# Hybrid transformer block: windowed attention, gated linear attention, convolutional gated feed-forward

A Trainium2 kernel in Tile, and a series of changes to it. Each change is traced through the code, then its result is given.

The kernel walks a list of weight chunks: each is loaded by DMA, split into a high and a low float32r part, and multiplied on TensorE in three products by `mm3` or `fo_mm`. Attention and the gated linear recurrence run as Python generators that `tick` advances between matmuls, so their instructions fall among the projections. A prologue under `in_order` scales `x` by the norm gain, transposes it into `hT`, computes the row scales `r_col`, and fills `zk` from the first two weight chunks through `kvg`. PSUM tiles share the tag `ps` with eight slots, and temporary SBUF tiles share slots by size class. Matmuls and transposes are kept in program order, `in_order` chains each engine's instructions in the prologue, and tracked data dependencies supply the rest.

## The inputs

The reference program's inputs, by name, type and shape:

~~~text
x: float32 [1, 512, 1024]
ln_mix_g: float32 [1, 1024]
w_in: float32 [1, 1024, 5904]
q_norm_g: float32 [1, 64]
k_norm_g: float32 [1, 64]
sinks: float32 [1, 8]
w_gk_up: float32 [1, 16, 512]
b_gk: float32 [1, 512]
gla_norm_g: float32 [1, 256]
w_branch_a: float32 [1, 512, 1024]
w_branch_b: float32 [1, 1024, 1024]
w_out: float32 [1, 1024, 1024]
ln_ffn_g: float32 [1, 1024]
w_ffn_in: float32 [1, 1024, 5632]
conv_w: float32 [1, 3, 2816]
conv_b: float32 [1, 2816]
w_ffn_out: float32 [1, 2816, 1024]
~~~

## The kernel

This version passes the check below.

~~~python
from contextlib import ExitStack, contextmanager
import concourse.bass as bass
import concourse.tile as tile
from concourse import mybir
from concourse.masks import make_identity
from concourse._compat import with_exitstack
F32 = mybir.dt.float32
F32R = mybir.dt.float32r
U32 = mybir.dt.uint32
AF = mybir.ActivationFunctionType
ALU = mybir.AluOpType
AX = mybir.AxisListType.X
P = 128
S = 512
D = 1024
NB = S // P
KT = D // P
HQ, HKV, DH = 8, 2, 64
HB, DK, DV = 4, 128, 256
RANK = 16
FF = 2816
NF = FF // P
EPS = 1e-6
O_QA, O_KA, O_QB, O_KB, O_VB, O_RB, O_GK, O_GA, O_GB = 0, 512, 768, 1280, 1792, 2816, 3840, 3856, 4880
STAGES = (32, 8, 2, 1)
NEG = -1.0e30
WARM = 8
@with_exitstack
def hybrid_trunk(ctx: ExitStack, tc: tile.TileContext, x, ln_mix_g, w_in, q_norm_g, k_norm_g, sinks, w_gk_up,
                 b_gk, gla_norm_g, w_branch_a, w_branch_b, w_out, ln_ffn_g, w_ffn_in, conv_w, conv_b, w_ffn_out,
                 out):
    nc = tc.nc
    x, out = x[0], out[0]
    w_in, w_a, w_b, w_o, w_fi, w_fo = (w[0] for w in (w_in, w_branch_a, w_branch_b, w_out, w_ffn_in, w_ffn_out))
    const = ctx.enter_context(tc.tile_pool(name="const", bufs=1))
    wpool = ctx.enter_context(tc.tile_pool(name="wpool", bufs=1))
    apool = ctx.enter_context(tc.tile_pool(name="apool", bufs=1))
    tpool = ctx.enter_context(tc.tile_pool(name="tpool", bufs=1))
    psum = ctx.enter_context(tc.tile_pool(name="psum", bufs=1, space=bass.MemoryType.PSUM))
    uid = [0]
    def nm(s):
        uid[0] += 1
        return f"{s}_{uid[0]}"
    def ctile(shape, name, dt=F32):
        return const.tile(shape, dt, tag=name, name=name)
    def slot(name, dt=F32):
        return apool.tile([P, 2048], dt, tag="slot", name=nm(name), bufs=10)
    def tmp(shape, name, dt=F32):
        n = 1
        for d in shape[1:]:
            n *= d
        tag, size, bufs = ("t0", 16, 12) if n <= 16 else ("t2", 514, 8) if n <= 514 else ("t4", 1040, 3)
        t = tpool.tile([P, size], dt, tag=tag, name=nm(name), bufs=bufs)[0:shape[0], 0:n]
        if len(shape) == 4:
            return t.rearrange("p (a b c) -> p a b c", a=shape[1], b=shape[2])
        return v3(t, shape[1]) if len(shape) == 3 else t
    def bank(name="ps"):
        return psum.tile([P, 512], F32, tag="ps", name=nm(name), bufs=8)
    def v3(ap, a):
        return ap.rearrange("p (a b) -> p a b", a=a)
    def order(ins):
        return tc.keep_in_program_order(ins)
    def matmul(ps, lhsT, rhs, start, stop):
        order(nc.tensor.matmul(ps, lhsT, rhs, start=start, stop=stop))
    def transpose(ps, src, idn):
        order(nc.tensor.transpose(ps, src, idn))
    @contextmanager
    def in_order():
        traced = nc.cur_bb.bb.instructions
        first = len(traced)
        yield
        prev = {}
        for ins in traced[first:]:
            if ins.engine in prev:
                tc.add_manual_dep(ins, prev[ins.engine], mybir.DependencyInfo(
                    mybir.DependencyClass.NoSync, mybir.DependencyReason.DATA), reason="in_order")
            prev[ins.engine] = ins.name
    clock, streams, done, last = [0.0], [], set(), {}
    def step(s):
        try:
            s[0] = clock[0] + next(s[1])
        except StopIteration:
            streams.remove(s)
    def tick(us):
        clock[0] += us
        for s in list(streams):
            if s[0] <= clock[0]:
                step(s)
    def spawn(gen):
        streams.append([clock[0], gen])
        return streams[-1]
    def drain(s):
        while s in streams:
            step(s)
    xs = [slot("x01"), slot("x23")]
    xt = [v3(xs[b // 2], 2)[:, b % 2, :] for b in range(NB)]
    nc.sync.dma_start(xt[0], x[0:P, :])
    mix_rows, mix_row = tmp([KT, P], "mix_rows"), tmp([1, D], "mix_row")
    nc.sync.dma_start(mix_rows, ln_mix_g[0].rearrange("(k p) -> k p", p=P))
    nc.sync.dma_start(mix_row, ln_mix_g)
    ident = ctile([P, P], "ident")
    make_identity(nc, ident)
    neghalf = ctile([P, 16], "neghalf")
    nc.vector.memset(neghalf, -0.5)
    ones = tmp([1, P], "ones")
    nc.vector.memset(ones, 1.0)
    nc.scalar.activation(tmp([P, 16], "table"), neghalf, AF.Square)
    ps = bank("warm")
    for _ in range(WARM):
        matmul(ps[:, 0:P], ident, ident, True, True)
    mix_g = ctile([P, KT], "mix_g")
    r_col, r_row = ctile([P, NB], "r_col"), ctile([P, S], "r_row")
    ps = bank()
    transpose(ps[:, 0:KT], mix_rows[0:KT, 0:P], ident[0:KT, 0:KT])
    nc.vector.tensor_copy(mix_g, ps[:, 0:KT])
    R_CW, R_CB, R_BG, R_GN, R_Q, R_K, NR = 0, 66, 88, 92, 94, 95, 96
    prm = ctile([P, NR], "prm")
    sink = ctile([P, HQ], "sink")
    mask = {}
    def load_params():
        rows = tmp([P, P], "prm_rows")
        nc.sync.dma_start(rows[R_CW:R_CB, :], conv_w[0].rearrange("w (j p) -> (w j) p", p=P))
        nc.sync.dma_start(rows[R_CB:R_BG, :], conv_b[0].rearrange("(j p) -> j p", p=P))
        nc.sync.dma_start(rows[R_BG:R_GN, :], b_gk[0].rearrange("(j p) -> j p", p=P))
        nc.sync.dma_start(rows[R_GN:R_Q, :], gla_norm_g[0].rearrange("(j p) -> j p", p=P))
        for i in range(2):
            nc.sync.dma_start(rows[R_Q:R_K, i * DH:(i + 1) * DH], q_norm_g)
            nc.sync.dma_start(rows[R_K:NR, i * DH:(i + 1) * DH], k_norm_g)
        nc.sync.dma_start(sink, sinks.broadcast_to([P, HQ]))
        return rows
    def params(rows):
        ps = bank()
        transpose(ps[:, 0:NR], rows[0:NR, :], ident[0:NR, 0:NR])
        nc.vector.tensor_copy(prm, ps[:, 0:NR])
        nc.vector.tensor_scalar_mul(prm[:, R_Q:R_K], prm[:, R_Q:R_K], DH ** -0.5)
    def make_masks():
        low = ctile([P, P], "low")
        nc.gpsimd.memset(low, 1.0)
        nc.gpsimd.affine_select(out=low, in_=low, compare_op=ALU.is_ge, fill=0.0, base=0, pattern=[[-1, P]],
                                channel_multiplier=1)
        upp = ctile([P, P], "upp")
        nc.gpsimd.memset(upp, 1.0)
        nc.gpsimd.affine_select(out=upp, in_=upp, compare_op=ALU.is_ge, fill=0.0, base=0, pattern=[[1, P]],
                                channel_multiplier=-1)
        slow = ctile([P, P], "slow")
        nc.gpsimd.memset(slow, 1.0)
        nc.gpsimd.affine_select(out=slow, in_=slow, compare_op=ALU.is_ge, fill=0.0, base=-1, pattern=[[-1, P]],
                                channel_multiplier=1)
        for L in STAGES:
            per = 4 if L > 1 else 2
            ng = P // (per * L)
            m = ctile([P, per - 1, ng], f"smask{L}")
            nc.gpsimd.memset(m, 1.0)
            for j in range(per - 1):
                nc.gpsimd.affine_select(out=m[:, j, :], in_=m[:, j, :], compare_op=ALU.is_ge, fill=0.0, base=-j * L,
                                        pattern=[[-per * L, ng]], channel_multiplier=1)
                nc.gpsimd.affine_select(out=m[:, j, :], in_=m[:, j, :], compare_op=ALU.is_ge, fill=0.0,
                                        base=(j + 1) * L - 1, pattern=[[per * L, ng]], channel_multiplier=-1)
            mask[L] = m
        mask.update(low=low, upp=upp, slow=slow)
    units, chunks = [], []
    def unit(loads, shape):
        units.append((loads, shape, []))
        return len(units) - 1
    def chunk(u, sl, shape, mm):
        chunks.append((u, sl, shape, mm))
    loaded = {}
    def load(u):
        if u in loaded or u >= len(units):
            return
        loads, shape, _ = units[u]
        n = shape[0] * shape[1]
        t = wpool.tile([P, 2048], F32, tag="raw", name=nm("raw"), bufs=3)[:, :n]
        t = t.rearrange("p (a b) -> p a b", a=shape[0])
        for dst, src in loads:
            nc.sync.dma_start(t[:, :, dst[0]:dst[1]], src)
        loaded[u] = t
    split, o1 = {}, []
    def do_split(i):
        if i not in split and i < len(chunks):
            run(split_steps(i))
    def split_steps(i):
        u, sl, shape, _ = chunks[i]
        for uu in range(u, u + 3 if i > 1 else 2):
            load(uu)
        n = shape[0] * shape[1]
        src = loaded[u][:, sl[0], sl[1]]
        if i in o1:
            t = slot("wo1", F32R)
            h, l = t[:, 0:n], t[:, D:D + n]
        else:
            h = wpool.tile([P, 1088], F32R, tag="wh", name=nm("wh"), bufs=4)[:, :n]
            l = wpool.tile([P, 1088], F32R, tag="wl", name=nm("wl"), bufs=4)[:, :n]
        split[i] = h, l = [t.rearrange("p (a b) -> p a b", a=shape[0]) for t in (h, l)]
        half = shape[0] // 2 if i < 2 else shape[0]
        for k in range(0, shape[0], half):
            k = slice(k, k + half)
            nc.scalar.copy(h[:, k], src[:, k])
            nc.vector.tensor_sub(l[:, k], src[:, k], h[:, k].bitcast(F32))
            yield
    def mm3(ps, lh, ll, rh, rl, first, last):
        matmul(ps, lh, rh, first, False)
        matmul(ps, lh, rl, False, False)
        matmul(ps, ll, rh, False, last)
    def rstd(ss, n, scale, name, r=None):
        t = tmp([P, n], name + "_v")
        nc.vector.tensor_scalar(t, ss, scale, EPS, ALU.mult, ALU.add)
        r = tmp([P, n], name + "_r") if r is None else r
        nc.gpsimd.tensor_tensor(r, t, neghalf[:, 0:n], ALU.pow)
        return r
    def act_pair(tag):
        h = apool.tile([P, KT, S], F32R, tag=tag + "h", name=nm(tag + "h"), bufs=1)
        l = apool.tile([P, KT, S], F32R, tag=tag + "l", name=nm(tag + "l"), bufs=1)
        return h, l
    def norm(src, gain, out):
        ss = tmp([P, 1], "nss")
        nc.scalar.activation(out, src, AF.Square, accum_out=ss)
        r = rstd(ss, 1, 1.0 / D, "n")
        nc.vector.scalar_tensor_tensor(out, src, r, gain, ALU.mult, ALU.mult)
    def mix_steps(b):
        tok = slice(b * P, (b + 1) * P)
        H, L = (t[:, :, tok] for t in hT)
        pss = []
        for half in range(2):
            w = slice(half * 512, (half + 1) * 512)
            if b > 0:
                nc.vector.tensor_tensor(xg[b % 2][:, w], xt[b][:, w], mix_g_rows[half], ALU.mult)
                yield
            pss.append(bank())
            for i in range(4):
                c = slice((4 * half + i) * P, (4 * half + i + 1) * P)
                transpose(pss[half][:, i * P:(i + 1) * P], (xg[b % 2] if b else xt[b])[:, c], ident)
            yield
        for half in range(2):
            if b > 0:
                ks = slice(4 * half, 4 * half + 4)
                nc.scalar.copy(H[:, ks, :], v3(pss[half], 4))
                nc.vector.tensor_sub(L[:, ks, :], v3(pss[half], 4), H[:, ks, :].bitcast(F32))
            else:
                for i in range(4):
                    k = 4 * half + i
                    ps, g = pss[half][:, i * P:(i + 1) * P], mix_g[:, k:k + 1]
                    nc.scalar.mul(H[:, k, :], ps, g)
                    nc.vector.scalar_tensor_tensor(L[:, k, :], ps, g, H[:, k, :].bitcast(F32), ALU.mult, ALU.subtract)
            yield
    def mix_norm(b):
        ss = tmp([P, 1], "nss")
        nc.scalar.activation(tmp([P, D], "t4a"), xt[b], AF.Square, accum_out=ss)
        rstd(ss, 1, 1.0 / D, "n", r_col[:, b:b + 1])
    def transpose_steps(h, H, L, b):
        pss = [bank() for _ in range(2)]
        dst = [(slice(None), slice(4 * half, 4 * half + 4), slice(b * P, (b + 1) * P)) for half in range(2)]
        for half, ps in enumerate(pss):
            for i in range(4):
                k = 4 * half + i
                transpose(ps[:, i * P:(i + 1) * P], h[:, k * P:(k + 1) * P], ident)
        yield
        for d, ps in zip(dst, pss):
            nc.scalar.copy(H[d], v3(ps, 4))
            yield
        for d, ps in zip(dst, pss):
            nc.vector.tensor_sub(L[d], v3(ps, 4), H[d].bitcast(F32))
            yield
    def run(steps):
        for _ in steps:
            pass
    hT = act_pair("act")
    st = {}
    def tok_major(act, key, ncols, kts, first, last, evac):
        def mm(i):
            H, L = act()
            if first:
                st[key] = [bank() for _ in range(NB)]
            wh, wl = split[i]
            for j, k in enumerate(kts):
                for b in range(NB):
                    sl = (slice(None), k, slice(b * P, (b + 1) * P))
                    f, l_ = first and j == 0, last and j == len(kts) - 1
                    ps = st[key][b][:, 0:ncols]
                    mm3(ps, H[sl], L[sl], wh[:, j, :], wl[:, j, :], f, l_)
                    if l_:
                        evac(b, ps)
                    tick(3 * ncols / 2400)
            if last:
                done.add(key)
        return mm
    def col_major(act, kt, evac, ncol=1, toks=None):
        def mm(i):
            H, L = act()
            wh, wl = split[i]
            for c in range(ncol):
                ps = bank()
                for t0, t1 in toks or ((0, S),):
                    for k in range(kt):
                        w = slice(c * P, (c + 1) * P)
                        mm3(ps[:, t0:t1], wh[:, k, w], wl[:, k, w], H[:, k, t0:t1], L[:, k, t0:t1], k == 0,
                            k == kt - 1)
                        if k == kt - 1 and t1 == S:
                            evac(c, ps)
                        tick(3 * (t1 - t0) / 2400)
        return mm
    def win(c0, c1, k0=0, k1=KT, w=w_in):
        return w.rearrange("(k p) c -> p k c", p=P)[:, k0:k1, c0:c1]
    act_h = lambda: hT
    zk = slot("zk")[:, 0:NB * 272].rearrange("p (a b) -> p a b", a=NB)
    for u2 in range(2):
        u = unit([((0, 256), win(O_KA, O_QB, 4 * u2, 4 * u2 + 4)),
                  ((256, 272), win(O_GK, O_GA, 4 * u2, 4 * u2 + 4))], (4, 272))
        chunk(u, (slice(0, 4), slice(0, 272)), (4, 272), None)
    def kvg(b, half):
        ps = st["kvg", b] if half else bank()[:, 0:272]
        st["kvg", b] = ps
        wh, wl = split[half]
        for k in range(4):
            sl = (slice(None), 4 * half + k, slice(b * P, (b + 1) * P))
            mm3(ps, hT[0][sl], hT[1][sl], wh[:, k, :], wl[:, k, :], half + k == 0, half + k == 4)
        if half:
            nc.vector.tensor_scalar_mul(zk[:, b, :], ps, r_col[:, b:b + 1])
    def tok_group(act, key, w, c0, evac):
        for u2 in range(2):
            u = unit([((0, 512), win(c0, c0 + 512, 4 * u2, 4 * u2 + 4, w))], (4, 512))
            for c in range(2):
                k0 = 4 * u2 + 2 * c
                chunk(u, (slice(2 * c, 2 * c + 2), slice(0, 512)), (2, 512),
                      tok_major(act, key, 512, (k0, k0 + 1), k0 == 0, k0 == 6, evac))
    def col_group(act, w, c0, ntile, evac):
        for j in range(0, ntile, 2):
            u = unit([((0, 256), win(c0 + j * P, c0 + (j + 2) * P, 0, KT, w))], (KT, 256))
            for c in range(2):
                chunk(u, (slice(0, KT), slice(c * P, (c + 1) * P)), (KT, P),
                      col_major(act, KT, lambda _, ps, j=j + c: evac(j, ps)))
    zqs = []
    def zq(b):
        if not zqs:
            zqs.append(v3(slot("zq"), NB))
        return zqs[0][:, b, :]
    tok_group(act_h, "qa", w_in, O_QA, lambda b, ps: nc.scalar.mul(zq(b), ps, r_col[:, b:b + 1]))
    qk = []
    def qk_evac(which):
        def f(j, ps):
            if not qk:
                qk.extend(v3(slot("qk"), 2 * HB) for _ in range(2))
            for pair in range(2):
                o, t = qk[pair][:, HB * which + j, :], slice(256 * pair, 256 * pair + 256)
                if which == 0:
                    nc.vector.scalar_tensor_tensor(o, ps[:, t], DK ** -0.5, r_row[:, t], ALU.mult, ALU.mult)
                else:
                    nc.vector.tensor_tensor(o, ps[:, t], r_row[:, t], ALU.mult)
        return f
    col_group(act_h, w_in, O_QB, HB, qk_evac(0))
    col_group(act_h, w_in, O_KB, HB, qk_evac(1))
    vb_s = []
    def vb(b):
        if not vb_s:
            vb_s.extend((slot("vb01"), slot("vb23")))
        return v3(vb_s[b // 2], 2)[:, b % 2, :]
    for half in range(2):
        tok_group(act_h, f"vb{half}", w_in, O_VB + 512 * half,
                  lambda b, ps, half=half: nc.scalar.mul(vb(b)[:, half * 512:(half + 1) * 512], ps, r_col[:, b:b + 1]))
    gates = {}
    def gate(which, j):
        key = (which, j // 4)
        if key not in gates:
            gates[key] = v3(slot(f"gate{which}"), 4)
        return gates[key][:, j % 4, :]
    def gate_evac(which):
        def f(j, ps):
            nc.vector.tensor_tensor(gate(which, j), ps, r_row, ALU.mult)
        return f
    col_group(act_h, w_in, O_GA, KT, gate_evac("a"))
    yaT, ybT, mT, h2T = [], [], [], []
    n_a = len(chunks)
    for j in range(0, KT, 4):
        u = unit([((0, 512), win(j * P, (j + 4) * P, 0, 4, w_a))], (4, 512))
        for c in range(2):
            def evac_a(c2, ps, j=j + 2 * c):
                g = gate("a", j + c2)
                nc.vector.tensor_tensor(g, ps, g, ALU.mult)
            chunk(u, (slice(0, 4), slice(c * 256, (c + 1) * 256)), (4, 256), col_major(lambda: yaT, 4, evac_a, 2))
    col_group(act_h, w_in, O_GB, KT, gate_evac("b"))
    n_rb0 = len(chunks)
    def rb_evac(half):
        def f(b, ps):
            y = vb(b)[:, half * 512:(half + 1) * 512]
            s = tmp([P, 512], "t2a")
            r = r_col[:, b:b + 1]
            nc.scalar.activation(s, ps, AF.Sigmoid, scale=r)
            nc.vector.scalar_tensor_tensor(s, ps, r, s, ALU.mult, ALU.mult)
            nc.vector.tensor_tensor(y, y, s, ALU.mult)
        return f
    for half in range(2):
        tok_group(act_h, f"rb{half}", w_in, O_RB + 512 * half, rb_evac(half))
    n_rb = len(chunks)
    class Halves:
        def __init__(self, pair):
            self.pair = pair
        def __getitem__(self, sl):
            p, k, t = sl
            return self.pair[k // 4][p, k % 4, t]
    def evac_b(j, ps):
        if not mT:
            for n in ("mh", "ml"):
                mT.append([v3(slot(n, F32R), 4) for _ in range(2)])
        H, L = (m[j // 4][:, j % 4, :] for m in mT)
        g = gate("b", j)
        nc.vector.tensor_tensor(g, ps, g, ALU.mult)
        nc.vector.tensor_tensor(g, g, gate("a", j), ALU.add)
        nc.scalar.copy(H, g)
        nc.vector.tensor_sub(L, g, H.bitcast(F32))
    def branch_first(i):
        if i < n_rb + 3:
            return
        pss = [bank() for _ in range(4)]
        for half in range(2):
            if half:
                drain(busy["yb"])
            H, L = ybT[half]
            for c, ps in enumerate(pss):
                wh, wl = split[n_rb + c]
                for k in range(4):
                    kk = 4 * half + k
                    mm3(ps, wh[:, kk, :], wl[:, kk, :], H[:, k, :], L[:, k, :], kk == 0, kk == KT - 1)
                    tick(3 * S / 2400)
                if half:
                    evac_b(c, ps)
    act_y = lambda: (Halves([ybT[0][0], ybT[1][0]]), Halves([ybT[0][1], ybT[1][1]]))
    for j in range(0, KT, 2):
        u = unit([((0, 256), win(j * P, (j + 2) * P, 0, KT, w_b))], (KT, 256))
        for c in range(2):
            chunk(u, (slice(0, KT), slice(c * P, (c + 1) * P)), (KT, P), branch_first if j < 4 else
                  col_major(act_y, KT, lambda _, ps, j=j + c: evac_b(j, ps)))
    x1s = []
    def x1(b):
        return v3(x1s[b // 2], 2)[:, b % 2, :]
    act_m = lambda: (Halves(mT[0]), Halves(mT[1]))
    def out_evac(b, ps):
        y = x1(b)[:, 0:512]
        nc.vector.tensor_tensor(y, ps, y, ALU.add)
    tok_group(act_m, "o0", w_o, 0, out_evac)
    n_o0 = len(chunks)
    for u2 in range(2):
        u = unit([((0, 512), win(512, 1024, 4 * u2, 4 * u2 + 4, w_o))], (4, 512))
        for c in range(2):
            o1.append(len(chunks))
            def mm_o1(i, end=len(o1) == 4):
                if not end:
                    return
                H, L = act_m()
                for b in range(NB):
                    ps = bank()
                    for k in range(KT):
                        wh, wl = (t[:, k % 2, :] for t in split[o1[k // 2]])
                        sl = (slice(None), k, slice(b * P, (b + 1) * P))
                        mm3(ps, H[sl], L[sl], wh, wl, k == 0, k == KT - 1)
                        if b and k == 5:
                            run(transpose_steps(h, h2T[0], h2T[1], b - 1))
                    y = x1(b)[:, 512:1024]
                    nc.vector.tensor_tensor(y, ps, y, ALU.add)
                    h = tmp([P, D], "h2")
                    norm(x1(b), st["g2"], h)
                    do_split(i + 1 + b)
                st["h2"] = h
            chunk(u, (slice(2 * c, 2 * c + 2), slice(0, 512)), (2, 512), mm_o1)
    n_o = len(chunks)
    gT_s = []
    def gT(j):
        while len(gT_s) <= j // 4:
            gT_s.append(v3(slot("gT"), 4))
        return gT_s[j // 4][:, j % 4, :]
    conv = {}
    def evac_fa(j, ps):
        a = tmp([P, S + 2], "conva")
        nc.gpsimd.memset(a[:, 0:2], 0.0)
        nc.scalar.copy(a[:, 2:S + 2], ps)
        t = tmp([P, S], "t2a")
        col = lambda w: prm[:, R_CW + w * NF + j:R_CW + w * NF + j + 1]
        nc.scalar.activation(t, ps, AF.Identity, bias=prm[:, R_CB + j:R_CB + j + 1], scale=col(2))
        nc.vector.scalar_tensor_tensor(t, a[:, 1:S + 1], col(1), t, ALU.mult, ALU.add)
        nc.vector.scalar_tensor_tensor(t, a[:, 0:S], col(0), t, ALU.mult, ALU.add)
        nc.scalar.activation(t, t, AF.Silu)
        conv[j] = t
    def evac_fu(j, ps):
        nc.vector.tensor_tensor(gT(j), conv.pop(j), ps, ALU.mult)
    act_h2 = lambda: h2T
    def ffn_first(i):
        if i < n_o + 3:
            return
        pss = [bank() for _ in range(4)]
        for t0, t1 in ((0, 256), (256, S)):
            for c, ps in enumerate(pss):
                wh, wl = split[n_o + c]
                for k in range(KT):
                    mm3(ps[:, t0:t1], wh[:, k, :], wl[:, k, :], h2T[0][:, k, t0:t1], h2T[1][:, k, t0:t1], k == 0,
                        k == KT - 1)
                    if t0 == 0 and c == 2 and k == 0:
                        run(transpose_steps(st["h2"], h2T[0], h2T[1], NB - 1))
                if t0:
                    (evac_fa, evac_fu)[c % 2](c // 2, ps)
    for j in range(0, NF, 2):
        us = [unit([((0, 256), win(o + j * P, o + (j + 2) * P, 0, KT, w_fi))], (KT, 256)) for o in (0, FF)]
        for c in range(2):
            for u, ev in zip(us, (evac_fa, evac_fu)):
                chunk(u, (slice(0, KT), slice(c * P, (c + 1) * P)), (KT, P),
                      ffn_first if j == 0 else
                      col_major(act_h2, KT, lambda _, ps, j=j + c, ev=ev: ev(j, ps)))
    n_fi = len(chunks)
    fo_act = []
    def fo_split(j):
        if j < 2:
            H, L = tmp([P, S], "gh", F32R), tmp([P, S], "gl", F32R)
        else:
            if j == 2:
                fo_act.extend(act_pair("act"))
            H, L = (t[:, j % KT, :] for t in fo_act)
        nc.scalar.copy(H, gT(j))
        nc.vector.tensor_sub(L, gT(j), H.bitcast(F32))
        return H, L
    TAIL = 4
    fo = {}
    def fo_mm(i, j, b, half, wh, wl, H, L):
        ps = st["fo"][b][half]
        t, w = slice(b * P, (b + 1) * P), slice(half * 512, (half + 1) * 512)
        matmul(ps, H[:, t], wh[:, 0, w], start=j == 0, stop=False)
        matmul(ps, H[:, t], wl[:, 0, w], start=False, stop=False)
        matmul(ps, L[:, t], wh[:, 0, w], start=False, stop=j == NF - 1)
    def fo_chunk(j):
        def mm(i):
            if j == 0:
                st["fo"] = [[bank() for _ in range(2)] for _ in range(NB)]
            fo[j] = (i, j) + (split[i], fo_split(j))
            if j < NF - TAIL:
                for b in range(NB):
                    for half in range(2):
                        fo_mm(i, j, b, half, *split[i], *fo[j][3])
            elif j == NF - 1:
                for b in range(NB):
                    for half in range(2):
                        for jj in range(NF - TAIL, NF):
                            ii, _, (wh, wl), (H, L) = fo[jj]
                            fo_mm(ii, jj, b, half, wh, wl, H, L)
                        w = slice(half * 512, (half + 1) * 512)
                        o = tmp([P, 512], "t2a")
                        nc.vector.tensor_tensor(o, st["fo"][b][half], x1(b)[:, w], ALU.add)
                        nc.sync.dma_start(out[b * P:(b + 1) * P, w], o)
        return mm
    for j in range(0, NF, 2):
        u = unit([((0, D), w_fo.rearrange("(k p) c -> p k c", p=P)[:, j:j + 2, :])], (2, D))
        for c in range(2):
            chunk(u, (slice(c, c + 1), slice(0, D)), (1, D), fo_chunk(j + c))
    gla = {}
    def gla_gates():
        params(gla.pop("rows"))
        rb = tmp([P, NB, P], "rb")
        nc.vector.tensor_copy(rb, r_col.unsqueeze(2).broadcast_to([P, NB, P]))
        ps = bank()
        for b in range(NB):
            transpose(ps[:, b * P:(b + 1) * P], rb[:, b, :], ident)
        nc.vector.tensor_copy(r_row, ps)
        Bc = gla["B"] = v3(slot("bc"), HB)
        g3, w3, keep = tmp([P, NB, P], "g3"), tmp([P, S], "w3"), tmp([P, S], "keep")
        nc.gpsimd.memset(w3, 0.0)
        nc.gpsimd.memset(g3, 0.0)
        for i in range(3):
            nc.sync.dma_start(w3[32 * i:32 * i + RANK, :], w_gk_up[0])
            nc.gpsimd.tensor_copy(g3[:, :, 32 * i:32 * i + RANK], zk[:, :, 256:272])
        nc.gpsimd.memset(keep, 1.0)
        nc.gpsimd.memset(v3(keep, NB)[:, :, 0:1], 0.0)
        wst, gst = tmp([P, S], "wst", F32R), tmp([P, S], "gst", F32R)
        nc.scalar.copy(wst, w3)
        nc.vector.tensor_sub(wst[32:64, :], w3[32:64, :], wst[32:64, :].bitcast(F32))
        yield 2
        ps = bank()
        for b in range(NB):
            transpose(ps[:, b * P:(b + 1) * P], g3[:, b, :], ident)
        nc.scalar.copy(gst, ps)
        nc.vector.tensor_sub(gst[64:96, :], ps[64:96, :], gst[64:96, :].bitcast(F32))
        yield 3
        for h in range(HB):
            ps = bank()
            matmul(ps, wst[:, h * DK:(h + 1) * DK], gst, True, True)
            bias = prm[:, R_BG + h:R_BG + h + 1]
            a, m = tmp([P, S], "t2a"), tmp([P, S], "t2b")
            nc.scalar.activation(a, ps, AF.Abs, bias=bias)
            nc.vector.tensor_scalar(m, ps, bias, 0.0, ALU.add, ALU.min)
            nc.scalar.activation(a, a, AF.Exp, scale=-1.0)
            nc.scalar.activation(a, a, AF.Ln, bias=1.0)
            nc.vector.tensor_tensor(m, m, a, ALU.subtract)
            nc.vector.tensor_tensor_scan(Bc[:, h, :], keep, m, 0.0, ALU.mult, ALU.add)
            yield 4
    def gla_stream():
        scr = slot("scr")
        Sst = v3(scr[:, 0:D], HB)
        As = [v3(scr[:, D + 512 * i:D + 512 * (i + 1)], HB) for i in range(2)]
        def parts(n):
            t2 = slice(n % 2 * P, (n % 2 + 1) * P)
            return gla["B"][:, :, n * P:(n + 1) * P], qk[n // 2][:, 0:HB, t2], qk[n // 2][:, HB:2 * HB, t2]
        def stage(n, L):
            Bn, qn, kn = parts(n)
            per = 4 if L > 1 else 2
            group = lambda ap: ap.rearrange("p h (g t) -> p h g t", t=per * L)
            Bg, qg = group(Bn), group(qn)
            Q = [tmp([P, 2, 192], "stQ") for _ in range(2)]
            if L > 1:
                K = tmp([P, HB, P], "stK")
                Bl, Kl = (ap.rearrange("p h (a l) -> p h a l", l=L) for ap in (Bn, K))
                nc.vector.tensor_tensor(Kl, Bl[:, :, :, L - 1:L].broadcast_to([P, HB, P // L, L]), Bl, ALU.subtract)
                nc.scalar.activation(K, K, AF.Exp, scale=1.0 / 16.0)
                nc.gpsimd.tensor_tensor(K, K, kn, ALU.mult)
            else:
                K = kn
            c0 = 0 if L > 1 else P
            for i, q in enumerate(Q):
                hs = slice(2 * i, 2 * i + 2)
                v = q[:, :, c0:192].rearrange("p h (g t) -> p h g t", g=P // (per * L))
                cols = [(j, slice(sum(per - 1 - i for i in range(j)) * L, sum(per - 1 - i for i in range(j + 1)) * L))
                        for j in range(per - 1)]
                for j, c in cols:
                    t = slice((j + 1) * L, per * L)
                    r = Bg[:, hs, :, (j + 1) * L - 1:(j + 1) * L]
                    nc.vector.tensor_tensor(v[:, :, :, c], Bg[:, hs, :, t],
                                            r.broadcast_to([P, 2, P // (per * L), (per - 1 - j) * L]), ALU.subtract)
                nc.scalar.activation(q[:, :, c0:192], q[:, :, c0:192], AF.Exp, scale=1.0 / 16.0)
                for j, c in cols:
                    t = slice((j + 1) * L, per * L)
                    nc.gpsimd.tensor_tensor(v[:, :, :, c], v[:, :, :, c], qg[:, hs, :, t], ALU.mult)
                if L == 1:
                    nc.scalar.copy(q[:, :, 0:P], qn[:, hs, :])
            return K, Q, c0, cols
        seq = [(n, L) for n in range(NB) for L in STAGES]
        ahead = {}
        def prefetch(i):
            if i < len(seq):
                ahead[i] = stage(*seq[i])
        prefetch(0)
        yield 8
        for n in range(NB):
            Bn, qn, kn = parts(n)
            Bl = Bn[:, :, P - 1:P]
            A = As[n % 2]
            nc.gpsimd.memset(A, 0.0)
            kgT = None
            for s, L in enumerate(STAGES):
                i = n * len(STAGES) + s
                prefetch(i + 1)
                K, Q, c0, cols = ahead.pop(i)
                per = 4 if L > 1 else 2
                ng = P // (per * L)
                for x, q in enumerate(Q):
                    ps = bank()[:, 0:384].rearrange("p (h c) -> p h c", h=2)
                    for h in range(2):
                        matmul(ps[:, h, :], K[:, 2 * x + h, :], q[:, h, :], True, True)
                    Ah = A[:, 2 * x:2 * x + 2, :]
                    Ag = Ah.rearrange("p h (g t) -> p h g t", g=ng)
                    pg = ps[:, :, c0:192].rearrange("p h (g t) -> p h g t", g=ng)
                    if L == 1:
                        nc.vector.copy_predicated(Ah, ident.bitcast(U32).unsqueeze(1).broadcast_to([P, 2, P]),
                                                  ps[:, :, 0:P])
                    for j, c in cols:
                        m = mask[L].bitcast(U32)[:, j, :].unsqueeze(1).unsqueeze(3)
                        nc.vector.copy_predicated(Ag[:, :, :, (j + 1) * L:per * L],
                                                  m.broadcast_to([P, 2, ng, (per - 1 - j) * L]), pg[:, :, :, c])
                    if x == 0:
                        yield 1.2
                if s == 0 and n < NB - 1:
                    kg = tmp([P, HB, P], "kg")
                    nc.vector.tensor_tensor(kg, Bl.broadcast_to([P, HB, P]), Bn, ALU.subtract)
                    nc.scalar.activation(kg, kg, AF.Exp, scale=1.0 / 16.0)
                    nc.gpsimd.tensor_tensor(kg, kg, kn, ALU.mult)
                    dec = tmp([P, HB], "dec")
                    nc.scalar.activation(dec, Bl.rearrange("p h o -> p (h o)"), AF.Exp, scale=1.0 / 16.0)
                if s == 2 and n < NB - 1:
                    ps = bank()
                    for h in range(HB):
                        transpose(ps[:, h * P:(h + 1) * P], kg[:, h, :], ident)
                    kgT = tmp([P, HB, P], "kgT")
                    nc.scalar.copy(kgT, v3(ps, HB))
                if s == 2 and n > 0:
                    qg = tmp([P, HB, P], "qg")
                    nc.scalar.activation(qg, Bn, AF.Exp, scale=1.0 / 16.0)
                    nc.gpsimd.tensor_tensor(qg, qg, qn, ALU.mult)
                yield 2.4
            while "vb1" not in done:
                yield 0.5
            v = v3(vb(n), HB)
            ss = tmp([P, HB], "yss")
            sq = tmp([P, D], "t4a")
            pso = []
            for h2 in range(2):
                ps = bank()
                for h in range(2 * h2, 2 * h2 + 2):
                    o = ps[:, h % 2 * DV:(h % 2 + 1) * DV]
                    matmul(o, A[:, h, :], v[:, h, :], True, n == 0)
                    if n > 0:
                        matmul(o, qg[:, h, :], Sst[:, h, :], False, True)
                for h in range(2 * h2, 2 * h2 + 2):
                    o = ps[:, h % 2 * DV:(h % 2 + 1) * DV]
                    nc.scalar.activation(sq[:, h * DV:(h + 1) * DV], o, AF.Square, accum_out=ss[:, h:h + 1])
                    pso.append(o)
            if n < NB - 1:
                for h2 in range(2):
                    ps = bank()
                    for h in range(2 * h2, 2 * h2 + 2):
                        matmul(ps[:, h % 2 * DV:(h % 2 + 1) * DV], kgT[:, h, :], v[:, h, :], True, True)
                    for h in range(2 * h2, 2 * h2 + 2):
                        o = ps[:, h % 2 * DV:(h % 2 + 1) * DV]
                        if n == 0:
                            nc.scalar.copy(Sst[:, h, :], o)
                        else:
                            nc.vector.scalar_tensor_tensor(Sst[:, h, :], Sst[:, h, :], dec[:, h:h + 1], o,
                                                           ALU.mult, ALU.add)
            r = rstd(ss, HB, 1.0 / DV, "y")
            for h in range(HB):
                nc.vector.tensor_scalar_mul(v[:, h, :], pso[h], r[:, h:h + 1])
            yield 1
        done.add("gla")
    def yb_transpose(half):
        if half:
            ybT.append([t[:, 0:4, :] for t in act_pair("act")])
        else:
            ybT.append([v3(slot(s, F32R), 4) for s in ("ybh", "ybl")])
        H, L = ybT[half]
        for n in range(NB):
            ps = bank()
            for k in range(4):
                transpose(ps[:, k * P:(k + 1) * P], vb(n)[:, (4 * half + k) * P:(4 * half + k + 1) * P], ident)
            for e in range(2):
                dst = (slice(None), slice(e, 4, 2), slice(n * P, (n + 1) * P))
                src = v3(ps, 4)[:, e:4:2, :]
                g = prm[:, R_GN + e:R_GN + e + 1]
                nc.scalar.mul(H[dst], src, g)
                nc.vector.scalar_tensor_tensor(L[dst], src, g, H[dst].bitcast(F32), ALU.mult, ALU.subtract)
            yield 1.2
    def attn_norm(n):
        sq = tmp([P, 640], "t4a")
        nc.scalar.activation(sq[:, 0:512], zq(n), AF.Square)
        nc.scalar.activation(sq[:, 512:640], zk[:, n, 0:P], AF.Square)
        ss = tmp([P, HQ + HKV], "ass")
        nc.vector.tensor_reduce(ss, sq.rearrange("p (a b) -> p a b", b=DH), AX, ALU.add)
        r = rstd(ss, HQ + HKV, 1.0 / DH, "a")
        qn, kn = tmp([P, HQ, 2, DH], "qn"), tmp([P, HKV, 2, DH], "kn")
        nc.vector.tensor_tensor(qn, v3(zq(n), HQ).unsqueeze(2).broadcast_to([P, HQ, 2, DH]),
                                r[:, 0:HQ].unsqueeze(2).unsqueeze(3).broadcast_to([P, HQ, 2, DH]), ALU.mult)
        nc.vector.tensor_tensor(kn, v3(zk[:, n, 0:P], HKV).unsqueeze(2).broadcast_to([P, HKV, 2, DH]),
                                r[:, HQ:].unsqueeze(2).unsqueeze(3).broadcast_to([P, HKV, 2, DH]), ALU.mult)
        return qn, kn
    def attn_stream():
        kdT = slot("kdT", F32R).rearrange("p (k i t) -> p k i t", k=HKV, i=2)
        lowm = mask["low"].bitcast(U32).unsqueeze(1).broadcast_to([P, 2, P])
        twice = lambda t, c: t[:, c, :, :].rearrange("p i d -> p (i d)")
        nxt = attn_norm(0)
        yield 8
        for n in range(NB):
            qn, kn = nxt
            qaT = []
            for x in range(2):
                ps = bank()
                for c in range(4):
                    transpose(ps[:, c * P:(c + 1) * P], twice(qn, 4 * x + c), ident)
                q = tmp([P, 4, P], "qaT", F32R)
                nc.scalar.mul(q, v3(ps, 4), prm[:, R_Q:R_K])
                lo = slice(DH, P)
                nc.vector.scalar_tensor_tensor(q[lo], v3(ps[lo], 4), prm[lo, R_Q:R_K], q[lo].bitcast(F32), ALU.mult,
                                               ALU.subtract)
                qaT.append(q)
            ps = bank()
            for c in range(HKV):
                transpose(ps[:, c * P:(c + 1) * P], twice(kn, c), ident)
            h, l = (kdT[:, :, i, n * P:(n + 1) * P] for i in range(2))
            nc.scalar.mul(h, v3(ps[:, 0:256], HKV), prm[:, R_K:NR])
            nc.vector.scalar_tensor_tensor(l, v3(ps[:, 0:256], HKV), prm[:, R_K:NR], h.bitcast(F32), ALU.mult,
                                           ALU.subtract)
            cb = tmp([P, HQ, P + 2], "cb")
            if n == 0:
                nc.gpsimd.memset(cb[:, :, 0:P], NEG)
            nc.gpsimd.tensor_copy(cb[:, :, P:P + 1], sink.unsqueeze(2))
            yield 2.5
            k0 = max(0, n - 1)
            nk = (n + 1 - k0) * P
            for c in range(4):
                ps = v3(bank(), 2)
                for i in range(2):
                    h = 2 * c + i
                    for part in range(2):
                        matmul(ps[:, i, 0:nk], qaT[h // 4][:, h % 4, :], kdT[:, h // 4, part, k0 * P:(n + 1) * P],
                               part == 0, part == 1)
                dst = cb[:, 2 * c:2 * c + 2, 0:P]
                if n > 0:
                    nc.scalar.copy(dst, ps[:, :, 0:P])
                nc.vector.copy_predicated(dst, lowm, ps[:, :, nk - P:nk])
                if c % 2:
                    yield 0.6
            cbv = cb[:, :, 0:P + 1]
            m = tmp([P, HQ], "am")
            nc.vector.tensor_reduce(m, cbv, AX, ALU.max)
            nc.vector.tensor_tensor(cbv, cbv, m.unsqueeze(2).broadcast_to([P, HQ, P + 1]), ALU.subtract)
            nc.scalar.activation(cbv, cbv, AF.Exp)
            s = tmp([P, HQ], "as")
            nc.vector.tensor_reduce(s, cbv, AX, ALU.add)
            rs = tmp([P, HQ], "ars")
            nc.vector.reciprocal(rs, s)
            Pn = cb[:, :, 0:P]
            nc.vector.tensor_tensor(Pn, Pn, rs.unsqueeze(2).broadcast_to([P, HQ, P]), ALU.mult)
            if n < NB - 1:
                nxt = attn_norm(n + 1)
            yield 11
            Po, Pp = tmp([P, HQ, P], "Po"), n and tmp([P, HQ, P], "Pp")
            for g in range(2):
                ps = bank()
                for i in range(4):
                    transpose(ps[:, i * P:(i + 1) * P], Pn[:, 4 * g + i, :], ident)
                hs = slice(4 * g, 4 * g + 4)
                nc.vector.tensor_tensor(Po[:, hs, :], v3(ps, 4), mask["upp"].unsqueeze(1).broadcast_to([P, 4, P]),
                                        ALU.mult)
                if n > 0:
                    nc.vector.tensor_tensor(Pp[:, hs, :], v3(ps, 4),
                                            mask["slow"].unsqueeze(1).broadcast_to([P, 4, P]), ALU.mult)
                yield 1.6
            va = lambda b, k: zk[:, b, P + k * DH:P + (k + 1) * DH]
            yield 2
            for k in range(HKV):
                ps = bank()
                for i in range(2):
                    o = ps[i * DH:(i + 1) * DH, 0:256]
                    hs = slice(4 * k + i, 4 * k + 4, 2)
                    matmul(o, va(n, k), Po[:, hs, :], True, n == 0)
                    if n > 0:
                        matmul(o, va(n - 1, k), Pp[:, hs, :], False, True)
                nc.scalar.copy(v3(zq(n), 4)[:, 2 * k:2 * k + 2, :], v3(ps[:, 0:256], 2))
            yield 0.5
        yaT.extend(v3(slot(s, F32R), 4) for s in ("yah", "yal"))
        H, L = yaT
        for k in range(4):
            src = zqs[0].rearrange("p b (k t) -> p k b t", k=4)[:, k, :, :]
            nc.scalar.copy(v3(H[:, k, :], NB), src)
            nc.vector.tensor_sub(v3(L[:, k, :], NB), src, v3(H[:, k, :], NB).bitcast(F32))
            yield 1
        done.add("attn")
    def gate_sigmoids(which):
        for key in ((which, 0), (which, 1)):
            for j in range(4):
                g = gates[key][:, j, :]
                nc.scalar.activation(g, g, AF.Sigmoid)
                yield 2
    load(0)
    nc.sync.dma_start(xt[1], x[P:2 * P, :])
    load(1)
    for b in range(2, NB):
        nc.sync.dma_start(xt[b], x[b * P:(b + 1) * P, :])
    t = [mix_steps(b) for b in range(NB)]
    w = [split_steps(i) for i in range(2)]
    def go(*steps):
        for g in steps:
            next(g)
    xg = slot("xg")
    xg = [xg[:, 0:D], xg[:, D:2 * D]]
    mix_g_rows = []
    with in_order():
        go(t[0], t[0])
        for half in range(2):
            mix_g_rows.append(bank())
            matmul(mix_g_rows[half], ones, mix_row[:, half * 512:(half + 1) * 512], True, True)
        go(t[0], w[0], w[0], t[0])
        kvg(0, 0)
        mix_norm(0)
        go(t[1], t[1], t[1], t[1], t[1], t[1], w[1], w[1])
        kvg(1, 0)
        go(t[2], t[2], t[2], t[2])
        kvg(0, 1)
        mix_norm(1)
        go(t[2], t[2])
        kvg(1, 1)
        mix_norm(2)
        go(t[3], t[3], t[3], t[3], t[3], t[3])
        kvg(2, 0)
        kvg(2, 1)
        mix_norm(3)
        do_split(2)
        kvg(3, 0)
        kvg(3, 1)
        do_split(3)
        make_masks()
    busy = {}
    for i in range(len(chunks)):
        if i < 2:
            continue
        for k in range(3):
            do_split(i + k)
        if i == 2:
            gla["rows"] = load_params()
            busy["gates"] = spawn(gla_gates())
        if i == n_o0 - 4:
            x1s.extend((slot("x1a"), slot("x1b")))
            for b in range(NB):
                nc.sync.dma_start(x1(b), x[b * P:(b + 1) * P, :])
            st["g2"] = tmp([P, D], "g2")
            nc.sync.dma_start(st["g2"], ln_ffn_g.broadcast_to([P, D]))
        if i == n_o0:
            h2T.extend(act_pair("act"))
        if i == n_a:
            busy["siga"] = spawn(gate_sigmoids("a"))
            drain(busy["attn"])
            if "gla" not in busy:
                busy["gla"] = spawn(gla_stream())
        if i == n_rb0:
            busy["sigb"] = spawn(gate_sigmoids("b"))
        if i == n_rb0 + 3:
            drain(busy["gla"])
        if i == n_rb - 4:
            busy["yb"] = spawn(yb_transpose(0))
        if i == n_rb:
            drain(busy["yb"])
            busy["yb"] = spawn(yb_transpose(1))
        chunks[i][3](i)
        if "qa" in done and "attn" not in busy:
            busy["attn"] = spawn(attn_stream())
        if "vb0" in done and "gla" not in busy and busy["attn"] not in streams:
            drain(busy["gates"])
            busy["gla"] = spawn(gla_stream())
_INS = ["x", "ln_mix_g", "w_in", "q_norm_g", "k_norm_g", "sinks", "w_gk_up", "b_gk", "gla_norm_g", "w_branch_a",
        "w_branch_b", "w_out", "ln_ffn_g", "w_ffn_in", "conv_w", "conv_b", "w_ffn_out"]
_OUTS = [((1, 512, 1024), "float32")]
def kernel(**inputs):
    import numpy as _np
    import concourse.bacc as _bacc
    import concourse.tile as _tile
    from concourse import mybir as _mybir
    from concourse.bass_utils import run_bass_kernel_spmd as _run
    nc = _bacc.Bacc("TRN2", target_bir_lowering=False, num_devices=1)
    arrays, args = {}, []
    for name in _INS:
        a = _np.ascontiguousarray(inputs[name])
        arrays[f"in_{name}_dram"] = a
        args.append(nc.dram_tensor(f"in_{name}_dram", a.shape, _mybir.dt.from_np(a.dtype), kind="ExternalInput").ap())
    for i, (shape, dtype) in enumerate(_OUTS):
        dt = _mybir.dt.from_np(_np.dtype(dtype))
        args.append(nc.dram_tensor(f"out_{i}_dram", shape, dt, kind="ExternalOutput").ap())
    with _tile.TileContext(nc) as tc:
        hybrid_trunk(tc, *args)
    r = _run(nc, [arrays], core_ids=[0])
    return r.results[0]["out_0_dram"]
~~~

## The check

Each version is built for the chip and then run in the instruction-level simulator with its race detector on. The run must end, and the outputs must be finite and agree with the reference within bounds. A version can fail by a data race (a PSUM bank conflict among them), a semaphore race, a deadlock, NaN or inf, wrong values, a read of memory that it has not written, or a refusal by the build. The simulator fills memory that was never written with NaN and refuses most reads of bytes that still belong to an earlier tile. Tile gives a tile its slot at its first write; tiles of one tag take their slots in the order in which the code first writes them, while other ready work may be reordered; a deadlock over slots is found when the kernel is built.

## Change 1, to the kernel above

~~~diff
--- before.py
+++ after.py
@@ -24,7 +24,6 @@
 O_QA, O_KA, O_QB, O_KB, O_VB, O_RB, O_GK, O_GA, O_GB = 0, 512, 768, 1280, 1792, 2816, 3840, 3856, 4880
 STAGES = (32, 8, 2, 1)
 NEG = -1.0e30
-WARM = 8
 @with_exitstack
 def hybrid_trunk(ctx: ExitStack, tc: tile.TileContext, x, ln_mix_g, w_in, q_norm_g, k_norm_g, sinks, w_gk_up,
                  b_gk, gla_norm_g, w_branch_a, w_branch_b, w_out, ln_ffn_g, w_ffn_in, conv_w, conv_b, w_ffn_out,
@@ -105,9 +104,11 @@
     ones = tmp([1, P], "ones")
     nc.vector.memset(ones, 1.0)
     nc.scalar.activation(tmp([P, 16], "table"), neghalf, AF.Square)
-    ps = bank("warm")
-    for _ in range(WARM):
-        matmul(ps[:, 0:P], ident, ident, True, True)
+    warm = bank("warm")
+    def fill(n):
+        for _ in range(n):
+            matmul(warm[:, 0:P], ident, ident, True, True)
+    fill(6)
     mix_g = ctile([P, KT], "mix_g")
     r_col, r_row = ctile([P, NB], "r_col"), ctile([P, S], "r_row")
     ps = bank()
@@ -237,10 +238,11 @@
                 nc.scalar.copy(H[:, ks, :], v3(pss[half], 4))
                 nc.vector.tensor_sub(L[:, ks, :], v3(pss[half], 4), H[:, ks, :].bitcast(F32))
             else:
-                for i in range(4):
-                    k = 4 * half + i
-                    ps, g = pss[half][:, i * P:(i + 1) * P], mix_g[:, k:k + 1]
+                ks = [(k, pss[half][:, k % 4 * P:(k % 4 + 1) * P], mix_g[:, k:k + 1])
+                      for k in range(4 * half, 4 * half + 4)]
+                for k, ps, g in ks:
                     nc.scalar.mul(H[:, k, :], ps, g)
+                for k, ps, g in ks:
                     nc.vector.scalar_tensor_tensor(L[:, k, :], ps, g, H[:, k, :].bitcast(F32), ALU.mult, ALU.subtract)
             yield
     def mix_norm(b):
@@ -314,8 +316,8 @@
         for k in range(4):
             sl = (slice(None), 4 * half + k, slice(b * P, (b + 1) * P))
             mm3(ps, hT[0][sl], hT[1][sl], wh[:, k, :], wl[:, k, :], half + k == 0, half + k == 4)
-        if half:
-            nc.vector.tensor_scalar_mul(zk[:, b, :], ps, r_col[:, b:b + 1])
+    def kvg_out(b):
+        nc.vector.tensor_scalar_mul(zk[:, b, :], st["kvg", b], r_col[:, b:b + 1])
     def tok_group(act, key, w, c0, evac):
         for u2 in range(2):
             u = unit([((0, 512), win(c0, c0 + 512, 4 * u2, 4 * u2 + 4, w))], (4, 512))
@@ -859,25 +861,32 @@
         for half in range(2):
             mix_g_rows.append(bank())
             matmul(mix_g_rows[half], ones, mix_row[:, half * 512:(half + 1) * 512], True, True)
-        go(t[0], w[0], w[0], t[0])
+        go(t[0], w[0], w[0], t[1])
+        fill(2)
         kvg(0, 0)
+        go(t[1], t[1], t[1], t[0], w[1], w[1])
+        fill(2)
+        go(t[1], t[1])
         mix_norm(0)
-        go(t[1], t[1], t[1], t[1], t[1], t[1], w[1], w[1])
         kvg(1, 0)
         go(t[2], t[2], t[2], t[2])
         kvg(0, 1)
+        go(t[2], t[2])
         mix_norm(1)
-        go(t[2], t[2])
+        kvg_out(0)
         kvg(1, 1)
-        mix_norm(2)
         go(t[3], t[3], t[3], t[3], t[3], t[3])
+        kvg_out(1)
         kvg(2, 0)
         kvg(2, 1)
-        mix_norm(3)
+        mix_norm(2)
         do_split(2)
+        kvg_out(2)
         kvg(3, 0)
         kvg(3, 1)
+        mix_norm(3)
         do_split(3)
+        kvg_out(3)
         make_masks()
     busy = {}
     for i in range(len(chunks)):
~~~

The change spreads the warm-up matmuls over `fill` calls on one kept `warm` bank, separates the block-0 copies from their subtractions, splits `kvg_out` from `kvg`, and reorders the prologue. Two things are to be checked: whether the eight `ps` slots suffice in PE program order while `warm` and the `kvg` banks stay live, and whether `r_col[:, b:b + 1]` is written before each `kvg_out(b)`.

`bank()` hands out one-bank tiles under the tag `ps` with `bufs=8`. In TensorE's order the first writes are `warm`, the `mix_rows` transpose, two banks of `t[0]`, two of `mix_g_rows`, `st["kvg", 0]`, then two of `t[1]`. Before the ninth, the copy into `mix_g` has freed the second tile, and the third step of `t[0]` has emptied its first bank. Seven are live: `warm`, one of `t[0]`, two `mix_g_rows`, one `kvg`, two of `t[1]`. The last `fill(2)` ends `warm`. When `t[2]` writes its banks, six are live: two `mix_g_rows`, two `kvg` and its own two. `kvg_out(0)` frees one `kvg` bank before `t[3]`. Eight slots suffice.

`rstd` in `mix_norm(b)` writes `r_col[:, b:b + 1]`. `mix_norm(0)` stands before `kvg(1, 0)`, and `kvg_out(0)` follows `mix_norm(1)`. `kvg_out(1)` follows the six steps of `t[3]`. `mix_norm(2)`, `do_split(2)`, `kvg_out(2)` stand in that order, as do `mix_norm(3)`, `do_split(3)`, `kvg_out(3)`.

Each `kvg_out(b)` also follows `kvg(b, 1)`, so its sum of 24 matmuls is complete. All four blocks of `zk` are written before any stream reads them. `kvg(0, 0)` reads block 0 of `hT` at k = 0 to 3, which the third step of `t[0]` wrote; k = 4 to 7 are read by `kvg(0, 1)`, behind the fourth step. In the split loops each copy into `H` still stands ahead of its own subtraction.

Verdict: it passes the check.

Result: the version passed the check.

## Change 2, to the kernel above

~~~diff
--- before.py
+++ after.py
@@ -105,9 +105,11 @@
     ones = tmp([1, P], "ones")
     nc.vector.memset(ones, 1.0)
     nc.scalar.activation(tmp([P, 16], "table"), neghalf, AF.Square)
-    ps = bank("warm")
-    for _ in range(WARM):
-        matmul(ps[:, 0:P], ident, ident, True, True)
+    warm = bank("warm")
+    def fill(n):
+        for _ in range(n):
+            matmul(warm[:, 0:P], ident, ident, True, True)
+    fill(6)
     mix_g = ctile([P, KT], "mix_g")
     r_col, r_row = ctile([P, NB], "r_col"), ctile([P, S], "r_row")
     ps = bank()
@@ -859,10 +861,13 @@
         for half in range(2):
             mix_g_rows.append(bank())
             matmul(mix_g_rows[half], ones, mix_row[:, half * 512:(half + 1) * 512], True, True)
-        go(t[0], w[0], w[0], t[0])
+        go(t[0], w[0], w[0], t[1])
+        fill(2)
         kvg(0, 0)
+        go(t[1], t[1], t[1], t[0], w[1], w[1])
+        fill(2)
+        go(t[1], t[1])
         mix_norm(0)
-        go(t[1], t[1], t[1], t[1], t[1], t[1], w[1], w[1])
         kvg(1, 0)
         go(t[2], t[2], t[2], t[2])
         kvg(0, 1)
~~~

The change replaces the eight warm-up matmuls by `fill` calls on a `warm` bank kept into the prologue, and starts `t[1]` before the last step of `t[0]`. Two things are to be checked: whether `kvg(0, 0)` reads only slices of `hT` and `split[0]` already written, and whether the `ps` tiles first written between `fill` calls find free slots while `warm` is live.

`kvg(0, 0)` reads `hT` at k = 0 to 3 for block 0, and all four rows of `split[0]`. The third step of `t[0]` is its `half` = 0 pass, which writes `H[:, k, :]` and `L[:, k, :]` for k = 0 to 3. The two steps of `w[0]` write rows 0 to 1 and 2 to 3 of both split parts. All stand in `go(t[0], w[0], w[0], t[1])`, ahead of `kvg(0, 0)`. In the prologue, k = 4 to 7 of block 0 are read on TensorE only by `kvg(0, 1)`, behind the fourth step of `t[0]`.

The tag `ps` has eight slots. Before the last `fill(2)`, nine tiles are first written: `warm`, the `mix_rows` bank, two of `t[0]`, two `mix_g_rows`, one `kvg` bank and two of `t[1]`. The copy into `mix_g` frees the second, and the third step of `t[0]` frees its first bank; neither waits on `t[1]`. Seven remain live, so the ninth tile has a slot.

After that `fill(2)`, `warm` is released. When `t[2]` writes its banks, two `mix_g_rows`, two `kvg` and its own two make six. The generators get exactly 4 and 6 steps, and every `mix_norm(b)` still precedes `kvg(b, 1)`.

Verdict: it passes the check.

Result: the version passed the check.

## Change 3, on top of change 2

~~~diff
--- before.py
+++ after.py
@@ -24,7 +24,6 @@
 O_QA, O_KA, O_QB, O_KB, O_VB, O_RB, O_GK, O_GA, O_GB = 0, 512, 768, 1280, 1792, 2816, 3840, 3856, 4880
 STAGES = (32, 8, 2, 1)
 NEG = -1.0e30
-WARM = 8
 @with_exitstack
 def hybrid_trunk(ctx: ExitStack, tc: tile.TileContext, x, ln_mix_g, w_in, q_norm_g, k_norm_g, sinks, w_gk_up,
                  b_gk, gla_norm_g, w_branch_a, w_branch_b, w_out, ln_ffn_g, w_ffn_in, conv_w, conv_b, w_ffn_out,
@@ -239,10 +238,11 @@
                 nc.scalar.copy(H[:, ks, :], v3(pss[half], 4))
                 nc.vector.tensor_sub(L[:, ks, :], v3(pss[half], 4), H[:, ks, :].bitcast(F32))
             else:
-                for i in range(4):
-                    k = 4 * half + i
-                    ps, g = pss[half][:, i * P:(i + 1) * P], mix_g[:, k:k + 1]
+                ks = [(k, pss[half][:, k % 4 * P:(k % 4 + 1) * P], mix_g[:, k:k + 1])
+                      for k in range(4 * half, 4 * half + 4)]
+                for k, ps, g in ks:
                     nc.scalar.mul(H[:, k, :], ps, g)
+                for k, ps, g in ks:
                     nc.vector.scalar_tensor_tensor(L[:, k, :], ps, g, H[:, k, :].bitcast(F32), ALU.mult, ALU.subtract)
             yield
     def mix_norm(b):
@@ -871,17 +871,17 @@
         kvg(1, 0)
         go(t[2], t[2], t[2], t[2])
         kvg(0, 1)
+        go(t[2], t[2])
         mix_norm(1)
-        go(t[2], t[2])
         kvg(1, 1)
-        mix_norm(2)
         go(t[3], t[3], t[3], t[3], t[3], t[3])
         kvg(2, 0)
         kvg(2, 1)
-        mix_norm(3)
+        mix_norm(2)
         do_split(2)
         kvg(3, 0)
         kvg(3, 1)
+        mix_norm(3)
         do_split(3)
         make_masks()
     busy = {}
~~~

The change deletes `WARM`, issues the block-0 copies into `H` ahead of the subtractions into `L`, and moves the calls `mix_norm(1)`, `mix_norm(2)` and `mix_norm(3)` later in the prologue. Two things are to be checked: whether each `r_col[:, b:b + 1]` is written before the scaling into `zk` inside `kvg(b, 1)`, and whether each subtraction reads its own `H[:, k, :]` and `pss[half]` columns.

`kvg(b, 1)` closes with `nc.vector.tensor_scalar_mul(zk[:, b, :], ps, r_col[:, b:b + 1])`, and `mix_norm(b)` is the call that writes that column. `mix_norm(0)` stands before `kvg(0, 1)`, and `mix_norm(1)` directly before `kvg(1, 1)`, so columns 0 and 1 are ready. For block 2 the order is now `kvg(2, 0)`, `kvg(2, 1)`, `mix_norm(2)`.

`in_order` chains Vector's instructions as traced. The multiply of `kvg(2, 1)` therefore runs ahead of the `tensor_scalar` in `mix_norm(2)`, and the gpsimd `pow` that fills `r_col[:, 2:3]` needs that result. A read traced before its write has no producer to wait for; instead, the write waits for the read. The multiply takes 128 values of column 2 that nothing has written. `kvg(3, 1)` ahead of `mix_norm(3)` has the same fault in column 3, but it lies later in Vector's chain.

The block-0 subtractions are sound. Each tuple in `ks` holds its own `k`, columns and gain, and each subtraction reads the `H[:, k, :]` that the first loop wrote. The kernel already breaks at the scaling of block 2.

Verdict: it reads memory that it has not written, or goes out of bounds.

Result: the version read memory that it had not written, or went out of bounds.

~~~text
RuntimeError: Attempt to read data for sbuf tensor r_col_96 (id: 15) accessed memory that's uninitialized
~~~

## Change 4, on top of change 1

~~~diff
--- before.py
+++ after.py
@@ -24,6 +24,7 @@
 O_QA, O_KA, O_QB, O_KB, O_VB, O_RB, O_GK, O_GA, O_GB = 0, 512, 768, 1280, 1792, 2816, 3840, 3856, 4880
 STAGES = (32, 8, 2, 1)
 NEG = -1.0e30
+WARM = 8
 @with_exitstack
 def hybrid_trunk(ctx: ExitStack, tc: tile.TileContext, x, ln_mix_g, w_in, q_norm_g, k_norm_g, sinks, w_gk_up,
                  b_gk, gla_norm_g, w_branch_a, w_branch_b, w_out, ln_ffn_g, w_ffn_in, conv_w, conv_b, w_ffn_out,
@@ -238,11 +239,10 @@
                 nc.scalar.copy(H[:, ks, :], v3(pss[half], 4))
                 nc.vector.tensor_sub(L[:, ks, :], v3(pss[half], 4), H[:, ks, :].bitcast(F32))
             else:
-                ks = [(k, pss[half][:, k % 4 * P:(k % 4 + 1) * P], mix_g[:, k:k + 1])
-                      for k in range(4 * half, 4 * half + 4)]
-                for k, ps, g in ks:
+                for i in range(4):
+                    k = 4 * half + i
+                    ps, g = pss[half][:, i * P:(i + 1) * P], mix_g[:, k:k + 1]
                     nc.scalar.mul(H[:, k, :], ps, g)
-                for k, ps, g in ks:
                     nc.vector.scalar_tensor_tensor(L[:, k, :], ps, g, H[:, k, :].bitcast(F32), ALU.mult, ALU.subtract)
             yield
     def mix_norm(b):
~~~

The change restores the constant `WARM` and pairs each block-0 copy into `H` with its subtraction into `L` again in one loop. Two things are to be checked: whether each `scalar_tensor_tensor` into `L[:, k, :]` reads the `H[:, k, :]` that its own iteration wrote, and whether the prologue's slot order with the kept `warm` bank still holds under `in_order`.

In each iteration of `for i in range(4)`, Scalar writes `H[:, k, :]` from `pss[half][:, i * P:(i + 1) * P]`. Vector's `scalar_tensor_tensor` then reads the same columns, the same `g` and that `H[:, k, :]`. The read follows its write in the trace, so Vector waits for Scalar four times per half. Accesses of the two engines to one bank are serialised in traced order: copy k, subtraction k, copy k + 1. No copy waits on a later subtraction, so the chain runs through. `WARM` is used by no loop, since the warm-up goes through `fill`.

The `bank()` calls and TensorE's order do not move. Up to the second bank of `t[1]`, nine `ps` tiles are first written. By then the `mix_rows` bank has been copied to `mix_g`, and the third `t[0]` step has read out its first bank. Live are `warm`, one `t[0]` bank, two `mix_g_rows`, one `kvg` bank and two `t[1]` banks: seven of eight slots.

Beyond the four transposes into the bank, that release needs only the four copies and four subtractions of `half` = 0, none of which needs `t[1]`. The slot order holds.

Verdict: it passes the check.

Result: the version passed the check.

## Change 5, on top of change 2

~~~diff
--- before.py
+++ after.py
@@ -24,7 +24,6 @@
 O_QA, O_KA, O_QB, O_KB, O_VB, O_RB, O_GK, O_GA, O_GB = 0, 512, 768, 1280, 1792, 2816, 3840, 3856, 4880
 STAGES = (32, 8, 2, 1)
 NEG = -1.0e30
-WARM = 8
 @with_exitstack
 def hybrid_trunk(ctx: ExitStack, tc: tile.TileContext, x, ln_mix_g, w_in, q_norm_g, k_norm_g, sinks, w_gk_up,
                  b_gk, gla_norm_g, w_branch_a, w_branch_b, w_out, ln_ffn_g, w_ffn_in, conv_w, conv_b, w_ffn_out,
@@ -239,10 +238,11 @@
                 nc.scalar.copy(H[:, ks, :], v3(pss[half], 4))
                 nc.vector.tensor_sub(L[:, ks, :], v3(pss[half], 4), H[:, ks, :].bitcast(F32))
             else:
-                for i in range(4):
-                    k = 4 * half + i
-                    ps, g = pss[half][:, i * P:(i + 1) * P], mix_g[:, k:k + 1]
+                ks = [(k, pss[half][:, k % 4 * P:(k % 4 + 1) * P], mix_g[:, k:k + 1])
+                      for k in range(4 * half, 4 * half + 4)]
+                for k, ps, g in ks:
                     nc.scalar.mul(H[:, k, :], ps, g)
+                for k, ps, g in ks:
                     nc.vector.scalar_tensor_tensor(L[:, k, :], ps, g, H[:, k, :].bitcast(F32), ALU.mult, ALU.subtract)
             yield
     def mix_norm(b):
@@ -878,10 +878,11 @@
         go(t[3], t[3], t[3], t[3], t[3], t[3])
         kvg(2, 0)
         kvg(2, 1)
-        mix_norm(3)
+        mix_norm(2)
         do_split(2)
         kvg(3, 0)
         kvg(3, 1)
+        mix_norm(3)
         do_split(3)
         make_masks()
     busy = {}
~~~

The change deletes `WARM`, issues the block-0 copies ahead of their subtractions, puts `mix_norm(2)` where `mix_norm(3)` stood, and calls `mix_norm(3)` after `kvg(3, 1)`. Two things are to be checked: whether running `mix_norm(2)` at both of its places leaves `r_col[:, 2:3]` right for every reader, and whether `r_col[:, 3:4]` is written before `kvg(3, 1)` scales by it.

`mix_norm(2)` is called after `kvg(1, 1)` and again after `kvg(2, 1)`. Both calls square `xt[2]` and write the same 128 values to `r_col[:, 2:3]`. `kvg(2, 1)` reads the first write, the second write waits for that read, and the later copy of `r_col` into `rb` finds an equal value. Column 2 is right for every reader.

For column 3 the traced order is `kvg(3, 0)`, `kvg(3, 1)`, `mix_norm(3)`. `kvg(3, 1)` ends in `nc.vector.tensor_scalar_mul(zk[:, b, :], ps, r_col[:, b:b + 1])` with b = 3. The write comes from `rstd` in `mix_norm(3)`: a Vector `tensor_scalar` into `t`, then the gpsimd `pow` into `r_col[:, 3:4]`. `in_order` places the multiply before that `tensor_scalar` on Vector, and the `pow` needs `t`.

So the multiply runs while only columns 0, 1 and 2 are filled, and it has no earlier writer of column 3 to wait for. It scales block 3 by 128 values never written. The copy into `rb` depends on `mix_norm(3)` and comes after this read.

Verdict: it reads memory that it has not written, or goes out of bounds.

Result: the version read memory that it had not written, or went out of bounds.

~~~text
RuntimeError: Attempt to read data for sbuf tensor r_col_96 (id: 15) accessed memory that's uninitialized
~~~
